# A change to a kernel

A Trainium2 kernel in raw Bass. Each change is traced through the code before it is run; then its result is given, and at the end why.

## The inputs

From the reference program:

~~~python
D_MODEL = 1024
BATCH = 1
SEQ = 512
DEPTH = 1
HEAD_DIM = 64
BLK = 128
NEG_INF = -1e30
SWA_WINDOW = 128
A_Q_HEADS = 4
A_KV_HEADS = 2
A_GROUP = A_Q_HEADS // A_KV_HEADS
A_COLS = (A_Q_HEADS + 2 * A_KV_HEADS) * HEAD_DIM
DILATED_PAIRS = ((128, 1), (512, 4), (2048, 16))
B_N_GROUPS = len(DILATED_PAIRS)
B_HEADS_PER_GROUP = 4
B_HEADS = B_N_GROUPS * B_HEADS_PER_GROUP
B_COLS = 3 * B_HEADS * HEAD_DIM
SEQ_ALIGN = BLK * max(d for _, d in DILATED_PAIRS)
C_HEADS = 8
C_NOPE = 64
C_ROPE = 32
C_V = 64
Q_LORA = 256
KV_LORA = 128
ROPE_THETA = 10000.0
C_COLS = Q_LORA + KV_LORA + C_ROPE
N_IN = A_COLS + B_COLS + C_COLS
D_MIX = A_Q_HEADS * HEAD_DIM + B_HEADS_PER_GROUP * HEAD_DIM + C_HEADS * C_V
N_BUCKETS = 32
MAX_DISTANCE = 2048
N_BIAS_HEADS = A_Q_HEADS + B_HEADS
N_GROUPS = 4
EXPERTS_PER_GROUP = 8
N_EXPERTS = N_GROUPS * EXPERTS_PER_GROUP
TOP_K = 2
D_EXPERT = 256
ROW_BLK = 256
DEEPNORM_ALPHA = (2 * DEPTH) ** 0.25
DEEPNORM_BETA = (8 * DEPTH) ** -0.25
def setup_inputs(seed=0):
    out = dict(first_inputs(seed))
    for name, value in second_inputs(seed + 1).items():
        if name != "x":
            out[name + "_2"] = value
    return out
def setup_inputs(seed=0):
    import zlib
    import numpy as np
    out = dict(_drawn_inputs(seed))
    spreads = {}
    factors = {'sinks': 8.0,
     'rel_bias': 3.714,
     'mla_q_norm': 7.32,
     'mla_kv_norm': 3.995,
     'b_route_group': 4.434,
     'b_route_expert': 3.605,
     'norm_cross_2': 8.0,
     'norm_mem_2': 8.0,
     'norm_ffn_2': 2.768,
     'ev_attn_qk_gain_2': 8.0,
     'ev_mlstm_gain_2': 5.754,
     'od_na_qk_gain_2': 8.0,
     'od_na_rpb_2': 7.076,
     'od_diff_qk_gain_2': 7.369,
     'od_diff_lambda_2': 3.546,
     'od_diff_gain_2': 7.238,
     'ca_qk_gain_2': 8.0}
    for name, (base, spread) in spreads.items():
        noise = np.random.default_rng([zlib.crc32(name.encode()), seed]).standard_normal(out[name].shape)
        drawn = base * np.exp(spread * noise) if base else spread * noise
        out[name] = jnp.asarray(drawn.astype(out[name].dtype))
    for name, factor in factors.items():
        out[name] = (out[name] * factor).astype(out[name].dtype)
    return out
~~~

## The kernel

This version passes the check below. Parts that the changes do not touch are left out, as marked.

~~~python
import math
import numpy as np
import concourse.bass as bass
from concourse import mybir
from contextlib import ExitStack
F32 = mybir.dt.float32
F32R = mybir.dt.float32r
U32 = mybir.dt.uint32
ALU = mybir.AluOpType
ACT = mybir.ActivationFunctionType
AX_X = mybir.AxisListType.X
P = 128
T, D = 512, 1024
NB, KD = T // P, D // P
HD = 64
NEG = -1e30
A_HEADS, A_KV = 4, 2
B_GROUPS, B_HEADS = 3, 4
# ... lines 19 to 21 left out
C_QK = C_NOPE + C_ROPE
# ... lines 23 to 26 left out
N_GROUPS, PER_GROUP = 4, 8
N_EXPERTS, D_EXPERT = N_GROUPS * PER_GROUP, 256
ROWS = 64
N_OVER = (2 * T - 1) // ROWS
N_SLOT_BLOCKS = N_EXPERTS + N_OVER
ALPHA = 2 ** 0.25
GRID_W, NA_ROWS, NA_COLS = 64, 8, 16
# ... lines 34 to 38 left out
MEM = 256
# ... lines 40 to 44 left out
def constant_tables():
# ... lines 46 to 51 left out
    half = np.eye(GRID_W, dtype=f)[::-1]
# ... lines 53 to 67 left out
    def blocks(a):
# ... lines 69 to 79 left out
    names, parts, at, offs = list(out), [], 0, {}
# ... lines 81 to 98 left out
    nb = T5_BUCKETS // 2
# ... lines 100 to 106 left out
def column_layout():
# ... lines 108 to 113 left out
    at, offs = 0, {}
# ... lines 115 to 121 left out
class Tally:
    def __init__(self, sem, step, marks):
        self.sem, self.step, self.marks, self.n = sem, step, marks, 0
    def up(self, *event):
        self.n += self.step
        if event:
            self.marks[event] = (self.sem, self.n)
        return self.sem, self.step
    def note(self, *event):
        self.marks[event] = (self.sem, self.n)
    def now(self):
        return self.sem, self.n
class Quiet:
    def value_load(self, *_, **__):
        return 1
# ... lines 137 to 142 left out
        self.hi, self.lo = hi, lo
class Banks:
    def __init__(self, tiles):
        self.tiles, self.at = tiles, {}
# ... lines 147 to 151 left out
        before, self.freed[b], self.at[key] = self.freed[b], freed, b
# ... lines 153 to 157 left out
    def of(self, *key):
        return self.tiles[self.at.get(key, 0)]
class Region:
    def __init__(self, nc, at, end):
        self.nc, self.at, self.end, self.top = nc, at, end, at
    def tile(self, name, shape, dt=F32):
        size = (int(np.prod(shape[1:])) * 4 + 31) // 32 * 32
        t = self.nc.alloc_sbuf_tensor_at(name, shape, dt, offset=self.at)
        self.at += size
        assert self.at <= self.end, (name, self.at, self.end)
        self.top = max(self.top, self.at)
        return t
    def rest(self):
        return Region(self.nc, self.at, self.end)
class Lane:
    def __init__(self, tag, tallies, gu, down, gathered, stored, banks):
# ... lines 174 to 181 stand in the diff
    with ctx:
        marks, counting, tallies_all = {}, [True], []
        def sem(name):
            return ctx.enter_context(nc.semaphore(name))
        def landing(name):
            return tally_of(sem(name + "_landed"), 16)
# ... lines 188 to 190 left out
        def after(*event):
            if counting[0]:
                return marks.get(event, (TENSOR.sem, 1))
            return marks[event]
        TENSOR, VECTOR, SCALAR, GPSIMD = (tally_of(sem(n + "_done"), 1) for n in ("pe", "dve", "act", "pool"))
        W_IN = [landing(f"raw{i}") for i in range(N_RAW)]
        X_IN, CONST0, CONST1, COLS_IN, ROWS_IN = (landing(n) for n in ("x", "const0", "const1", "cols", "rows"))
        HOT_IN, TAB_IN, HOT2_IN, TAB2_IN, GB_IN, MEM_IN = (landing(n) for n in ("hot", "tab", "hot2", "tab2", "gb", "mem"))
        VECTORS = landing("vectors")
        COPIES = [landing(f"copies{i}") for i in range(4)]
# ... lines 201 to 207 stand in the diff
        main_banks = [ctx.enter_context(nc.psum_tensor(f"bank{i}", [P, 512], F32)) for i in range(8)]
        banks = Banks(main_banks)
        lanes = []
        for tag in ("first", "over"):
# ... lines 212 to 218 stand in the diff
                              Banks(main_banks) if lanes else banks))
        over_left = sem("over_left")
        FIRST, OVER = lanes
        lo_end, hi_end = (nc.sbuf_base + 31) // 32 * 32, nc.sbuf_usable_end // 32 * 32
        kept = Region(nc, lo_end, hi_end)
        n_const = max(a + w for a, w in OFF.values())
        n_col = max(a + w for a, w in COL.values())
        const = kept.tile("const", [P, n_const])
        cols = kept.tile("cols", [P, n_col])
# ... lines 228 to 239 stand in the diff
        hT = Halves(kept.tile("hT_hi", [P, KD, T], F32R), kept.tile("hT_lo", [P, KD, T], F32R))
        w_at = kept.at
        raws = [kept.tile(f"raw{i}", [P, RAW]) for i in range(N_RAW)]
        halves = [Halves(kept.tile(f"w_hi{i}", [P, RAW], F32R), kept.tile(f"w_lo{i}", [P, RAW], F32R)) for i in range(2)]
        stage_at = kept.at
        def region(at=None):
            return Region(nc, stage_at if at is None else at, hi_end)
        def con(name):
            a, w = OFF[name]
            return const[:, a:a + w]
# ... lines 250 to 255 left out
        ident = con("ident")
        n_first = OFF["ident"][1]
        def own(e, tally):
            if tally.n:
                e.wait_ge(*tally.now())
            return e
        def take(pe, key, *freed, hold=False, pool=banks):
            tile, before = pool.next(key, freed, hold)
            for event in before:
                pe.wait_ge(*after(*event))
            return tile
        def product(pe, dst, pairs, *event, tally=TENSOR):
            for i, (w, m) in enumerate(pairs):
                ins = pe.matmul(dst, w, m, start=(i == 0), stop=(i == len(pairs) - 1))
            ins.then_inc(*tally.up(*event))
# ... lines 271 to 279 left out
        def meet(e, stage):
            for name in ENGINES:
                e.wait_ge(*after("end", stage, name))
        stream, linear, split_early = [], {}, {}
        def plan(stage, *tasks, pooled=False, early=0):
            linear[stage] = []
            split_early[stage] = early
            for t, task in enumerate(tasks):
                kt, width = task["kt"], task["width"]
                nk = kt if kt * width <= RAW else RAW // width
# ... lines 290 to 294 left out
        def task(w, c0, width, outs=None, kt=KD, nb=NB, plain=False):
# ... lines 296 to 299 left out
        def load(sp, i):
# ... lines 301 to 303 left out
            t, k0, nk = p["task"], p["k0"], p["nk"]
            place = raw[:, 0:nk * t["width"]].rearrange("p (k n) -> p k n", k=nk)
            for d, w, c0, n in t["cols"]:
                src = w.rearrange("(k p) n -> p k n", p=P)[:, k0:k0 + nk, c0:c0 + n]
# ... lines 308 to 333 left out
        def tensor_linear(pe, stage, inT):
            for i, t, k0, nk in linear[stage]:
# ... lines 336 to 341 left out
                for o, (form, *at) in enumerate(job["outs"]):
                    for k in range(nk):
                        c, first, last = k0 + k, k0 + k == 0, k0 + k == job["kt"] - 1
                        if form == "tok":
                            tok, at_c = slice(at[0] * P, (at[0] + 1) * P), slice(at[1], at[1] + at[2])
                            ins = product3(pe, accs[o][:, 0:at[2]], (inT.hi[:, c, tok], inT.lo[:, c, tok]),
                                           (whi[:, k, at_c], wlo[:, k, at_c]), first, last)
                        else:
                            at_c = slice(at[0], at[0] + P)
                            ins = product3(pe, accs[o][:, 0:at[1]], (whi[:, k, at_c], wlo[:, k, at_c]),
# ... lines 352 to 381 left out
        def scalar_out(a, stage, t, o, dst, scale=None):
            a.wait_ge(*after(stage, "sum", t, o))
            src = banks.of(stage, t, o)[:, 0:dst.shape[-1]]
# ... lines 385 to 388 left out
        def vector_out(v, stage, t, o, dst, scale=None):
            v.wait_ge(*after(stage, "sum", t, o))
            src = banks.of(stage, t, o)[:, 0:dst.shape[-1]]
# ... lines 392 to 395 left out
        def tensor_turn(pe, stage, kt, src, nb=NB):
            for k in range(kt):
                bank = take(pe, (stage, "turned", k), (stage, "lo", k))
                for b in range(nb):
                    ins = pe.transpose(bank[:, b * P:(b + 1) * P], src(b, k), ident)
# ... lines 401 to 415 left out
                    v.tensor_tensor(lo, bank, hi, ALU.subtract).then_inc(*VECTOR.up(stage, "lo", k))
                else:
                    v.scalar_tensor_tensor(lo, bank, gain(k), hi, ALU.mult, ALU.subtract).then_inc(*VECTOR.up(stage, "lo", k))
# ... lines 419 to 480 left out
        def scalar_stack(a, stage, heads, hi, gain=None):
# ... lines 482 to 489 left out
                v.scalar_tensor_tensor(low, banks.of(stage, "turned", h)[HD:, :], 1.0 if gain is None else gain[HD:, :],
                                       low.bitcast(F32), ALU.mult, ALU.subtract).then_inc(*VECTOR.up(stage, "lo", h))
        def vector_stack_keys(v, stage, heads, hi, lo, gain=None):
            for h in heads:
                v.wait_ge(*after(stage, "hi", h))
                v.scalar_tensor_tensor(lo(h), banks.of(stage, "turned", h)[:, :], 1.0 if gain is None else gain,
                                       hi(h).bitcast(F32), ALU.mult, ALU.subtract).then_inc(*VECTOR.up(stage, "lo", h))
# ... lines 497 to 693 left out
        mem = region()
# ... lines 695 to 705 left out
        copies = nc.dram_tensor("bias_copies", (BIAS_HEADS, P, NREL), F32, kind="Internal").ap()
# ... lines 707 to 845 left out
        mem = for_b
        qB = mem.tile("qB", [P, B_GROUPS * B_HEADS, T])
# ... lines 848 to 854 left out
        for n in range(NB):
            k0 = max(n - 1, 0)
            w, far = (n + 1 - k0) * P, (n + 1) * P
            for h in range(B_HEADS):
                sc, bi, vs = [], [], []
                for g_ in range(B_GROUPS):
# ... lines 861 to 863 left out
                    bi.append(bias0[:, h, 256 - w:256] if g_ == 0 else biasB[:, 4 * (g_ - 1) + h, 512 - far:512])
                    vs += [vB[g_][:, b, h * HD:(h + 1) * HD] for b in range(b0, n + 1)]
# ... lines 866 to 876 stand in the diff
            for t in range(5):
                for o in range(4):
                    pe.wait_ge(*after("B", "out", t, o))
            pe.wait_ge(*after("B", "zero"))
# ... lines 881 to 888 left out
        def scalar_b(a):
            def empty(a, t, o):
                if o == 0 and t < B_GROUPS:
                    scalar_queries(a, "B", t, o, *queries_b(t, o))
                elif o % 2 == 0:
                    scalar_out(a, "B", t, o, empty_b(t, o))
            scalar_linear(a, "B", empty)
# ... lines 896 to 901 stand in the diff
                    vector_queries(v, "B", t, o, *queries_b(t, o))
                elif o % 2 == 1:
                    vector_out(v, "B", t, o, empty_b(t, o))
            vector_linear(v, "B", empty)
            v.wait_ge(*after("bias 0"))
            v.wait_ge(*after("bias B"))
            vector_attend(v, attB, lambda v, i: vector_biased(v, attB, i, biases_b[i]),
# ... lines 909 to 914 stand in the diff
        qC = mem.tile("qC", [P, C_HEADS, T])
        kC = mem.tile("kC", [P, C_HEADS, T])
# ... lines 917 to 943 left out
        def tensor_c(pe):
            tensor_linear(pe, "C", hT)
            pe.wait_ge(*after("C", "lat", NB - 1, 1))
            for k in range(3):
                bank = take(pe, ("C", "turned", k), ("C", "latT", k))
                for b in range(NB):
                    ins = pe.transpose(bank[:, b * P:(b + 1) * P], lat[:, b, k * P:(k + 1) * P], ident)
# ... lines 951 to 955 left out
            for b in range(NB):
# ... lines 957 to 964 left out
                for side, src in enumerate((q_tok[b % 2], k_tok[b % 2])):
                    for h0 in (0, 4):
                        bank = take(pe, ("C", "head", b, side, h0), ("C", "headT", b, side, h0))
                        for h in range(4):
                            ins = pe.transpose(bank[0:C_QK, h * P:(h + 1) * P], src[:, h0 + h, :], ident)
# ... lines 970 to 1071 left out
        mem = region()
# ... lines 1073 to 1077 left out
        def gpsimd_o(g):
            meet(g, "C")
            g.dma_start(gb1[:, :, :].rearrange("p a d -> p (a d)"), LN[:, 0:2 * D].to_broadcast([P, 2 * D])).then_inc(*GB_IN.up("gb1"))
        def tensor_o(pe):
            tensor_turn(pe, "yO", KD, y_block)
            pe.wait_ge(*after("yO", "lo", KD - 1))
            tensor_linear(pe, "O", hT)
# ... lines 1085 to 1090 left out
        def vector_o(v):
            vector_turn(v, "yO", KD, hT)
            def empty(v, t, o):
                half = slice(t * 512, (t + 1) * 512)
                v.wait_ge(*after("O", "sum", t, o))
                v.scalar_tensor_tensor(r1[:, o, half], x[:, o, half], ALPHA, banks.of("O", t, o)[:, :], ALU.mult, ALU.add,
                                       accum_out=sums1[:, o, t:t + 1]).then_inc(*VECTOR.up("O", "out", t, o))
            vector_linear(v, "O", empty)
            v.wait_ge(*after("gb1"))
# ... lines 1100 to 1111 stand in the diff
        em = mem.tile("em", [P, NB, NG, PER_GROUP])
        picked = mem.tile("picked", [P, 2, NB, NE])
        grp = mem.tile("grp", [P, NB, NG])
# ... lines 1115 to 1119 left out
        both = mem.tile("both", [P, NB, NE])
        per_e = mem.tile("per_e", [P, 6, NE])
        pair = mem.tile("pair", [P, NE, NE])
# ... lines 1123 to 1174 stand in the diff
            pe.wait_ge(*after("wr lo"))
            pe.wait_ge(*after("route", "lo", KD - 1))
            for b in range(NB):
                bank = take(pe, ("route", b), ("lg", b))
                blk = slice(b * P, (b + 1) * P)
                for k in range(KD):
                    ins = product3(pe, bank[:, 0:NG + NE], (hT.hi[:, k, blk], hT.lo[:, k, blk]),
                                   (wr.hi[:, k, :], wr.lo[:, k, :]), k == 0, k == KD - 1)
                ins.then_inc(*TENSOR.up("route", "sum", b))
            rank = take(pe, ("rank",), ("ranked",))
            total = take(pe, ("total",), ("counted",))
            pe.wait_ge(*after("both"))
            for b in range(NB):
# ... lines 1188 to 1197 stand in the diff
            scalar_turn(a, "route", KD, hT)
            a.wait_ge(*after("wr in"))
            a.copy(wr.hi[:, :, :], wr_raw[:, :, :]).then_inc(*SCALAR.up("wr hi"))
# ... lines 1201 to 1207 left out
        def vector_pick(v, dst, vals, n, best):
# ... lines 1209 to 1211 left out
            own(v, VECTOR).tensor_scalar(c, c, -1e4, 1e4, ALU.mult, ALU.add).then_inc(*VECTOR.up())
            own(v, VECTOR).tensor_tensor(c, c, iota[:, 0:n].unsqueeze(1).to_broadcast([P, NB, n]), ALU.add).then_inc(*VECTOR.up())
            own(v, VECTOR).tensor_reduce(least[:, :], c, AX_X, ALU.min).then_inc(*VECTOR.up())
# ... lines 1215 to 1221 stand in the diff
                            ALU.subtract).then_inc(*VECTOR.up("wr lo"))
            bias = rows[:, ROW_LAYOUT["b_group"][0]:ROW_LAYOUT["b_group"][0] + NG + NE]
            for b in range(NB):
                v.wait_ge(*after("route", "sum", b))
                v.tensor_tensor(lg[:, b, :], banks.of("route", b)[:, 0:NG + NE], bias, ALU.add).then_inc(*VECTOR.up("lg", b))
            vector_pick(v, grp[:, :, :], lg[:, :, 0:NG], NG, top[:, 0, :])
            own(v, VECTOR).tensor_tensor(eg[:, :, :], lg[:, :, 0:NG], last(top[:, 0, :], NG), ALU.subtract).then_inc(*VECTOR.up("eg"))
# ... lines 1229 to 1232 left out
            v.tensor_tensor(em[:, :, :, :], lg[:, :, NG:].rearrange("p b (g e) -> p b g e", g=NG),
                            grp[:, :, :].unsqueeze(3).to_broadcast(wide), ALU.mult).then_inc(*VECTOR.up())
            own(v, VECTOR).tensor_scalar(grp[:, :, :], grp[:, :, :], -1.0, -NEG, ALU.add, ALU.mult).then_inc(*VECTOR.up())
            own(v, VECTOR).tensor_tensor(em[:, :, :, :], em[:, :, :, :],
                                         grp[:, :, :].unsqueeze(3).to_broadcast(wide), ALU.add).then_inc(*VECTOR.up())
# ... lines 1238 to 1266 left out
            own(v, VECTOR).tensor_scalar(over_e[:, :], over_f[:, :], float(NE - 1), None, ALU.min).then_inc(*VECTOR.up())
            v.tensor_copy(over_n[:, :], last_row[:, NE - 1:NE]).then_inc(*VECTOR.up("over"))
            v.tensor_scalar(home, iota, float(ROWS), None, ALU.mult).then_inc(*VECTOR.up())
            v.tensor_scalar(away, first_row, float(ROWS), float((NE - 1) * ROWS), ALU.mult, ALU.add).then_inc(*VECTOR.up())
            own(v, VECTOR).tensor_tensor(away, away, home, ALU.subtract).then_inc(*VECTOR.up())
            ranks = banks.of("rank")[:, 0:NB * NE].rearrange("p (b e) -> p b e", b=NB)
            c = cand[:, :, :]
            own(v, VECTOR).tensor_scalar(c, ranks, float(ROWS), None, ALU.is_ge).then_inc(*VECTOR.up())
            own(v, VECTOR).tensor_tensor(c, c, away.unsqueeze(1).to_broadcast([P, NB, NE]), ALU.mult).then_inc(*VECTOR.up())
            own(v, VECTOR).tensor_tensor(c, c, ranks, ALU.add).then_inc(*VECTOR.up("ranked"))
            own(v, VECTOR).tensor_tensor(c, c, home.unsqueeze(1).to_broadcast([P, NB, NE]), ALU.add).then_inc(*VECTOR.up())
            for i in range(2):
# ... lines 1279 to 1396 stand in the diff
                e.wait_ge(*after(z.tag, "end", t.sem.name))
        def end_lane(z, t):
# ... lines 1399 to 1405 stand in the diff
            with pe.If(used != 0):
                meet_lane(pe, FIRST)
                tensor_experts(pe, OVER)
# ... lines 1409 to 1424 left out
        def vector_moe(v):
# ... lines 1426 to 1429 left out
            with v.If(used != 0):
                meet_lane(v, FIRST)
                vector_experts(v, OVER)
                end_lane(OVER, OVER.V)
                meet_lane(v, OVER)
            v.nop().then_inc(over_left, 1)
# ... lines 1436 to 1456 stand in the diff
        mem = region()
        r2 = mem.tile("r2", [P, NB, D])
        rows0 = mem.tile("rows0", [P, NB, D])
# ... lines 1460 to 1462 left out
        def gpsimd_combine(g):
            g.dma_start(gb2[:, :, :].rearrange("p a d -> p (a d)"), LN[:, 2 * D:4 * D].to_broadcast([P, 2 * D])).then_inc(
                *GB_IN.up("gb2"))
            for b in range(NB):
                for c in range(2):
                    i = c * NB + b
                    g.indirect_dma_start((rows0 if c else y)[:, b, :], None, y_dram,
                                         bass.IndirectOffsetOnAxis(dest[:, i:i + 1], 0)).then_inc(*PICK[i].up("picked", i))
# ... lines 1471 to 1508 left out
        mem = region()
# ... lines 1510 to 1612 left out
        mem = region()
# ... lines 1614 to 1934 left out
        FFN = [Ffn(l) for l in range(2)]
# ... lines 1936 to 2308 left out
        for tally in tallies_all:
# ... lines 2310 to 2330 left out
def arrange(inputs):
# ... lines 2332 to 2356 left out
    pad = PAD_C - (2 * NA_COLS - 1)
    rpb = np.pad(a["od_na_rpb_2"][0], ((0, 0), (0, 0), (pad // 2, pad // 2)))
# ... lines 2359 to 2371 stand in the diff
    }
    for l in range(2):
# ... lines 2374 to 2387 left out
~~~

## The check

Each version is built for the chip and then run in the instruction-level simulator with its race detector on. The run must end, and the outputs must be finite and agree with the reference within bounds. A version can fail by a data race, a semaphore race, a deadlock, NaN or inf, wrong values, a read of memory that it has not written, or a refusal by the build. The simulator fills memory that was never written with NaN and refuses most reads of bytes that still belong to an earlier tile.

## Change 1, to the kernel above

~~~diff
--- before.py
+++ after.py
@@ -174,8 +174,7 @@
         self.tag, (self.T, self.V, self.S, self.G) = tag, tallies
         self.gu, self.down, self.gathered, self.stored, self.banks = gu, down, gathered, stored, banks
 RAW, N_RAW = 2048, 2
-N_GU = N_DOWN = 4
-N_XG, AHEAD, N_YO = 5, 4, 3
+N_RING, N_DOWN, N_HI, N_XG, N_YO = 5, 4, 3, 3, 3
 KV = "k"
 def build(nc, I, OFF, COL, out):
     ctx = ExitStack()
@@ -201,7 +200,7 @@
         BIAS_A, BIAS_0, BIAS_B, T5_VECTORS = (landing(n) for n in ("bias_a", "bias_0", "bias_b", "t5_vectors"))
         T5_COPIES = landing("t5_copies")
         NEAR_IN, T5_IN = ([landing(f"{n}{i}") for i in range(2)] for n in ("near", "t5_"))
-        WR_IN, X_OUT, CLEAR, LIST_IN, REST = (landing(n) for n in ("w_route", "tokens", "cleared", "listed", "rest"))
+        WR_IN, CLEAR = landing("w_route"), landing("cleared")
         SCATTER = [landing(f"scattered{i}") for i in range(8)]
         PICK = [landing(f"picked{i}") for i in range(8)]
         OUT = landing("out")
@@ -212,7 +211,7 @@
             tallies = (TENSOR, VECTOR, SCALAR, GPSIMD)
             if lanes:
                 tallies = [tally_of(sem(f"over_{n}_done"), 1) for n in ("pe", "dve", "act", "pool")]
-            lanes.append(Lane(tag, tallies, [landing(f"{tag}_gate_up{i}") for i in range(N_GU)],
+            lanes.append(Lane(tag, tallies, [landing(f"{tag}_gate_up{i}") for i in range(2 * N_RING)],
                               [landing(f"{tag}_down{i}") for i in range(N_DOWN)],
                               [landing(f"{tag}_xg{i}") for i in range(N_XG)],
                               [landing(f"{tag}_yo{i}") for i in range(N_YO)],
@@ -228,12 +227,12 @@
         rows = kept.tile("rows", [P, N_ROW])
         ones = kept.tile("ones", [P, P])
         x = kept.tile("x", [P, NB, D])
+        y_at = kept.at
         y = kept.tile("y", [P, NB, D])
         gate = kept.tile("gate", [P, 2, NB])
         dest = kept.tile("dest", [P, 2 * NB], U32)
         over_e = kept.tile("over_e", [P, N_OVER], U32)
         over_n = kept.tile("over_n", [P, 1], U32)
-        token_u = kept.tile("token_u", [ROWS, N_SLOT_BLOCKS], U32)
         root = kept.tile("root", [P, 2, 48])
         gates_of = kept.tile("gates_of", [P, NB, 16])
         hT_at = kept.at
@@ -866,11 +865,20 @@
                 jobs.append(dict(scores=sc, v=vs, place=(h * HD, HD)))
                 biases_b.append(bi)
         attB = Attention("B", jobs, probB, turnedB, B_HEADS, stB)
+        x_dram = nc.dram_tensor("rows_in", (N_SLOT_BLOCKS * ROWS, D), F32, kind="Internal").ap()
+        y_dram = nc.dram_tensor("rows_out", (N_SLOT_BLOCKS * ROWS, D), F32, kind="Internal").ap()
         def gpsimd_b(g):
             meet(g, "A")
             pairs = qB.rearrange("p (i two) t -> p i two t", two=2)
             g.memset(pairs[HD:, :, 0, :], 0.0).then_inc(*GPSIMD.up())
             g.memset(pairs[0:HD, :, 1, :], 0.0).then_inc(*GPSIMD.up("B", "zero"))
+            own(g, GPSIMD)
+            g.wait_ge(*after("B", "out", 4, 3))
+            nothing = qB[HD:, 0, :].unsqueeze(1)
+            for rows_of, nb in ((x_dram, N_SLOT_BLOCKS), (y_dram[N_EXPERTS * ROWS:, :], N_OVER)):
+                g.dma_start(rows_of.rearrange("(p b) (h d) -> p (b h) d", p=HD, d=T),
+                            nothing.to_broadcast([HD, nb * D // T, T])).then_inc(*CLEAR.up("cleared"))
+            g.wait_ge(*after("cleared"))
             end("B", "pool")
         def tensor_b(pe):
             tensor_linear(pe, "B", hT)
@@ -896,6 +904,7 @@
             scalar_attend(a, attB, lambda a, i: scalar_biased(a, attB, i), follows="C")
             end("B", "act")
             meet(a, "B")
+            a.wait_ge(*after("cleared"))
         def vector_b(v):
             def empty(v, t, o):
                 if o == 1 and t < B_GROUPS:
@@ -909,6 +918,7 @@
                           lambda v, n: vector_head_out(v, attB, n, invB, y[:, n, 256:512], HD), follows="C")
             end("B", "dve")
             meet(v, "B")
+            v.wait_ge(*after("cleared"))
         mem = region()
         lat = mem.tile("lat", [P, NB, C_COLS])
         latT = mem.tile("latT", [P, 3, T])
@@ -1100,12 +1110,26 @@
             vector_norm(v, "n1", r1, sums1[:, :, :], stage1[:, 0:NB], stage1[:, NB:2 * NB], gb1[:, 0, :], gb1[:, 1, :])
             end("O", "dve")
         NE, NG = N_EXPERTS, N_GROUPS
-        x_dram = nc.dram_tensor("tokens", (T, D), F32, kind="Internal").ap()
-        token_of = nc.dram_tensor("token_of_row", (N_SLOT_BLOCKS * ROWS, 1), F32, kind="Internal").ap()
-        y_dram = nc.dram_tensor("expert_rows", (N_SLOT_BLOCKS * ROWS, D), F32, kind="Internal").ap()
+        GU, DOWN = KD * 2 * D_EXPERT, 2 * D
         mem = region(w_at)
-        gu_tiles = [mem.tile(f"gate_up{i}", [P, KD * 2 * D_EXPERT]) for i in range(N_GU)]
-        down_tiles = [mem.tile(f"down{i}", [P, 2 * D]) for i in range(N_DOWN)]
+        ring_at = [w_at + i * GU * 4 for i in range(N_RING)]
+        gu_raw = [region(at).tile(f"gate_up{i}", [P, GU]) for i, at in enumerate(ring_at)]
+        gu_lo = [region(at).tile(f"gate_up_lo{i}", [P, GU], F32R) for i, at in enumerate(ring_at)]
+        mem = region(w_at + N_RING * GU * 4)
+        down_tiles = [mem.tile(f"down{i}", [P, DOWN]) for i in range(N_DOWN)]
+        gu_hi = [mem.tile(f"gate_up_hi{i}", [P, GU // 2], F32R) for i in range(N_HI - 1)]
+        mem = region(hT_at)
+        xg = [mem.tile(f"xg{i}", [ROWS, D]) for i in range(N_XG)]
+        xgT = [mem.tile(f"xgT{i}", [P, KD, 2, ROWS], F32R) for i in range(2)]
+        gsum = mem.tile("gsum", [ROWS, 2 * D_EXPERT])
+        hid = mem.tile("hid", [ROWS, D_EXPERT])
+        hidT = [mem.tile(f"hidT{i}", [P, 2 * ROWS]) for i in range(2)]
+        gu_hi.append(mem.tile(f"gate_up_hi{N_HI - 1}", [P, GU // 2], F32R))
+        assert mem.at <= w_at
+        mem = region(y_at)
+        yo = [mem.tile(f"yo{i}", [ROWS, D]) for i in range(N_YO)]
+        gu_low = mem.tile("gu_low", [ROWS, 2 * D_EXPERT])
+        mem = region(y_at)
         wr_raw = mem.tile("wr_raw", [P, KD, NG + NE])
         wr = Halves(mem.tile("wr_hi", [P, KD, NG + NE], F32R), mem.tile("wr_lo", [P, KD, NG + NE], F32R))
         lg = mem.tile("lg", [P, NB, NG + NE])
@@ -1123,52 +1147,60 @@
         over = mem.tile("over", [P, N_OVER, NE])
         over_f = mem.tile("over_f", [P, N_OVER])
         dest_f = mem.tile("dest_f", [P, 2, NB])
-        zrow = mem.tile("zrow", [N_SLOT_BLOCKS, ROWS])
-        back = mem.tile("back", [N_SLOT_BLOCKS, ROWS])
+        assert mem.at <= y_at + NB * D * 4
         iota = con("iota")
-        def expert_source(w, e):
-            return w[e].rearrange("o (k p) n -> p (o k) n", p=P)
-        def sync_expert(sp, lane, j, e):
-            gu = gu_tiles[j % N_GU].rearrange("p (k n) -> p k n", k=KD)
-            down = down_tiles[j % N_DOWN].rearrange("p (k n) -> p k n", k=2)
-            if j - N_GU >= lane.blocks[0]:
-                sp.wait_ge(*after(lane.tag, "gu read", j - N_GU))
-            sp.dma_start(gu[:, :, 0:D_EXPERT], expert_source(I["w_gate"], e)).then_inc(*lane.gu[j % N_GU].up())
-            sp.dma_start(gu[:, :, D_EXPERT:], expert_source(I["w_up"], e)).then_inc(*lane.gu[j % N_GU].up(lane.tag, "gu in", j))
-            if j - N_GU >= lane.blocks[0]:
-                sp.wait_ge(*after(lane.tag, "down read", j - N_GU))
-            sp.dma_start(down, expert_source(I["w_down"], e)).then_inc(*lane.down[j % N_DOWN].up(lane.tag, "down in", j))
+        def sync_gate_up(sp, z, j, e):
+            for h in range(2):
+                c = slice(h * GU // 2, (h + 1) * GU // 2)
+                src = I["w_experts"][e, h].rearrange("o p n -> p (o n)")
+                sp.dma_start(gu_raw[j % N_RING][:, c], src).then_inc(*z.gu[j % N_RING * 2 + h].up(z.tag, "gu in", j, h))
+        def sync_down(sp, z, j, e):
+            src = I["w_experts"][e, 2].rearrange("o p n -> p (o n)")
+            sp.dma_start(down_tiles[j % N_DOWN][:, :], src).then_inc(*z.down[j % N_DOWN].up(z.tag, "down in", j))
+        def sync_rows(sp, z, j):
+            if j - N_XG >= z.blocks[0]:
+                sp.wait_ge(*after(z.tag, "xg read", j - N_XG))
+            sp.dma_start(xg[j % N_XG][:, :], x_dram[j * ROWS:(j + 1) * ROWS, :]).then_inc(*z.gathered[j % N_XG].up(z.tag, "gathered", j))
+        def sync_experts(sp, z, expert):
+            for j in z.blocks:
+                if j + N_RING <= z.blocks[-1]:
+                    e = expert(j + N_RING)
+                    sp.wait_ge(*after(z.tag, "gu read", j, 1))
+                    sync_gate_up(sp, z, j + N_RING, e)
+                if j + N_DOWN <= z.blocks[-1]:
+                    e = expert(j + N_DOWN)
+                    sp.wait_ge(*after(z.tag, "down read", j))
+                    sync_down(sp, z, j + N_DOWN, e)
+                if j + N_XG <= z.blocks[-1]:
+                    sync_rows(sp, z, j + N_XG)
+                for half in range(2):
+                    sp.wait_ge(*after(z.tag, "yo", j, half))
+                sp.dma_start(y_dram[j * ROWS:(j + 1) * ROWS, :], yo[j % N_YO][:, :]).then_inc(
+                    *z.stored[j % N_YO].up(z.tag, "stored", j))
+            for i in range(N_YO):
+                sp.wait_ge(*z.stored[i].now())
         def sync_route(sp):
-            meet(sp, "O")
+            sp.wait_ge(*after("yO", "turned", KD - 1))
             sp.dma_start(wr_raw[:, :, :], I["w_route"].rearrange("(k p) n -> p k n", p=P)).then_inc(*WR_IN.up("wr in"))
-            for j in range(NE):
-                sync_expert(sp, FIRST, j, slice(j, j + 1))
+            sp.wait_ge(*after("end", "O", "pe"))
+            for j in range(N_RING):
+                if j == 2:
+                    meet(sp, "O")
+                sync_gate_up(sp, FIRST, j, slice(j, j + 1))
+            for j in range(N_DOWN):
+                sync_down(sp, FIRST, j, slice(j, j + 1))
+            for i in range(2 * NB):
+                sp.wait_ge(*after("scattered", i))
+            for j in range(N_XG):
+                sync_rows(sp, FIRST, j)
         def gpsimd_route(g):
             end("O", "pool")
-            meet(g, "O")
-            g.dma_start(x_dram.rearrange("(b p) d -> p b d", p=P), x[:, :, :]).then_inc(*X_OUT.up("x out"))
-            g.wait_ge(*after("zrow"))
-            g.dma_start(token_of.rearrange("(b p) o -> b (p o)", p=ROWS), zrow[:, :]).then_inc(*CLEAR.up("cleared"))
-            rest = y_dram[NE * ROWS:, :]
-            for r0 in range(0, N_OVER * ROWS, T):
-                nb = min(NB, (N_OVER * ROWS - r0) // P)
-                g.dma_start(rest[r0:r0 + nb * P, :].rearrange("(b p) d -> p b d", p=P), x[:, 0:nb, :]).then_inc(*REST.up())
-                left = min(T, N_OVER * ROWS - r0) - nb * P
-                if left:
-                    g.dma_start(rest[r0 + nb * P:r0 + nb * P + left, :], x[0:left, 0, :]).then_inc(*REST.up())
-            REST.note("rest out")
             g.wait_ge(*after("cleared"))
             g.wait_ge(*after("dest"))
             for i in range(2 * NB):
-                g.indirect_dma_start(token_of, bass.IndirectOffsetOnAxis(dest[:, i:i + 1], 0),
-                                     con("token")[:, i % NB:i % NB + 1], None).then_inc(*SCATTER[i].up("scattered", i))
-            for i in range(2 * NB):
-                g.wait_ge(*after("scattered", i))
-            g.dma_start(back[:, :], token_of.rearrange("(b p) o -> b (p o)", p=ROWS)).then_inc(*LIST_IN.up("listed"))
+                g.indirect_dma_start(x_dram, bass.IndirectOffsetOnAxis(dest[:, i:i + 1], 0),
+                                     x[:, i % NB, :], None).then_inc(*SCATTER[i].up("scattered", i))
             end("route", "pool")
-            g.wait_ge(*after("tokens"))
-            g.wait_ge(*after("x out"))
-            g.wait_ge(*after("rest out"))
         def tensor_route(pe):
             meet(pe, "O")
             tensor_turn(pe, "route", KD, x_block)
@@ -1188,10 +1220,6 @@
                 product(pe, rank[:, b * NE:(b + 1) * NE],
                         [(con("before"), both[:, b, :])] + [(ones[:, :], both[:, m, :]) for m in range(b)], "rank", b)
             product(pe, total[:, 0:NE], [(ones[:, :], both[:, m, :]) for m in range(NB)], "total")
-            bank = take(pe, ("list",), ("tokens",))
-            pe.wait_ge(*after("listed"))
-            pe.transpose(bank[0:ROWS, 0:N_SLOT_BLOCKS], back[:, :],
-                         ident[0:N_SLOT_BLOCKS, 0:N_SLOT_BLOCKS]).then_inc(*TENSOR.up("list"))
             end("route", "pe")
         def scalar_route(a):
             meet(a, "O")
@@ -1215,7 +1243,6 @@
             own(v, VECTOR).tensor_tensor(dst, c, last(least[:, :], n), ALU.is_equal).then_inc(*VECTOR.up())
         def vector_route(v):
             meet(v, "O")
-            v.memset(zrow[:, :], 0.0).then_inc(*VECTOR.up("zrow"))
             vector_turn(v, "route", KD, hT)
             v.wait_ge(*after("wr hi"))
             v.tensor_tensor(wr.lo[:, :, :], wr_raw[:, :, :], wr.hi[:, :, :].bitcast(F32),
@@ -1279,118 +1306,144 @@
                 own(v, VECTOR).tensor_tensor(both[:, :, :], c, picked[:, i], ALU.mult).then_inc(*VECTOR.up())
                 own(v, VECTOR).tensor_reduce(dest_f[:, i, :], both[:, :, :], AX_X, ALU.add).then_inc(*VECTOR.up())
             own(v, VECTOR).tensor_copy(dest[:, :], dest_f[:, :, :].rearrange("p c b -> p (c b)")).then_inc(*VECTOR.up("dest"))
-            v.wait_ge(*after("list"))
-            v.tensor_copy(token_u[:, :], banks.of("list")[0:ROWS, 0:N_SLOT_BLOCKS]).then_inc(*VECTOR.up("tokens"))
             end("route", "dve")
-        mem = region(hT_at)
-        xg = [mem.tile(f"xg{i}", [ROWS, D]) for i in range(3)]
-        xgT = [mem.tile(f"xgT{i}", [P, KD * ROWS]) for i in range(2)]
-        yo = [mem.tile(f"yo{i}", [ROWS, D]) for i in range(N_YO)]
-        sg = mem.tile("sg", [ROWS, D_EXPERT])
-        hid = [mem.tile(f"hid{i}", [ROWS, D_EXPERT]) for i in range(2)]
-        hidT = [mem.tile(f"hidT{i}", [P, 2 * ROWS]) for i in range(2)]
-        assert mem.at <= w_at
-        mem = Region(nc, w_at + 24 * 4096, hi_end)
-        mem.at += (12 * 1024)
-        xg += [mem.tile(f"xg{i}", [ROWS, D]) for i in range(3, N_XG)]
-        def gather(g, z, j):
-            if j - N_XG >= z.blocks[0]:
-                g.wait_ge(*after(z.tag, "xg read", j - N_XG))
-            g.indirect_dma_start(xg[j % N_XG][:, :], None, x_dram, bass.IndirectOffsetOnAxis(token_u[:, j:j + 1], 0)).then_inc(
-                *z.gathered[j % N_XG].up(z.tag, "gathered", j))
-        def gpsimd_experts(g, z):
-            for j in z.blocks[0:AHEAD]:
-                gather(g, z, j)
-            for j in z.blocks:
-                if j + AHEAD <= z.blocks[-1]:
-                    gather(g, z, j + AHEAD)
-                if j > z.blocks[0]:
-                    gpsimd_store(g, z, j - 1)
-            gpsimd_store(g, z, z.blocks[-1])
-            for i in range(N_YO):
-                g.wait_ge(*z.stored[i].now())
-        def gpsimd_store(g, z, j):
-            g.wait_ge(*after(z.tag, "yo", j, 0))
-            g.wait_ge(*after(z.tag, "yo", j, 1))
-            g.dma_start(y_dram[j * ROWS:(j + 1) * ROWS, :], yo[j % N_YO][:, :]).then_inc(*z.stored[j % N_YO].up(z.tag, "stored", j))
-        def tensor_rows(pe, z, j, name, src, n, *ready):
-            bank = take(pe, (z.tag, name, j), (z.tag, name + "T", j), pool=z.banks)
-            pe.wait_ge(*after(z.tag, *ready))
-            for k in range(n):
-                ins = pe.transpose(bank[:, k * ROWS:(k + 1) * ROWS], src[:, k * P:(k + 1) * P], ident[0:ROWS, 0:ROWS])
-            ins.then_inc(*z.T.up(z.tag, name, j))
         def tensor_xg(pe, z, j):
-            tensor_rows(pe, z, j, "xg read", xg[j % N_XG], KD, "gathered", j)
+            bank = take(pe, (z.tag, "xg", j), (z.tag, "xg lo", j), pool=z.banks)
+            pe.wait_ge(*after(z.tag, "gathered", j))
+            for k in range(KD):
+                ins = pe.transpose(bank[:, k * ROWS:(k + 1) * ROWS], xg[j % N_XG][:, k * P:(k + 1) * P], ident[0:ROWS, 0:ROWS])
+            ins.then_inc(*z.T.up(z.tag, "xg read", j))
+        def tensor_hid(pe, z, j):
+            bank = take(pe, (z.tag, "hid", j), (z.tag, "hidT", j), pool=z.banks)
+            pe.wait_ge(*after(z.tag, "hid", j))
+            for k in range(2):
+                ins = pe.transpose(bank[:, k * ROWS:(k + 1) * ROWS], hid[:, k * P:(k + 1) * P], ident[0:ROWS, 0:ROWS])
+            ins.then_inc(*z.T.up(z.tag, "hid read", j))
+        def tensor_gate_up(pe, z, j):
+            bank = take(pe, (z.tag, "gu", j), (z.tag, "gsum", j), pool=z.banks)
+            pe.wait_ge(*after(z.tag, "xg lo", j))
+            nk = KD // 2
+            for h in range(2):
+                pe.wait_ge(*after(z.tag, "gu lo", j, h))
+                lo = gu_lo[j % N_RING][:, h * GU // 2:(h + 1) * GU // 2].rearrange("p (k n) -> p k n", k=nk)
+                hi = gu_hi[(2 * j + h) % N_HI][:, :].rearrange("p (k n) -> p k n", k=nk)
+                for k in range(nk):
+                    rows_of = xgT[j % 2][:, h * nk + k].rearrange("p a r -> p (a r)")
+                    pe.matmul(bank[:, :], rows_of, hi[:, k, :], start=(h + k == 0), stop=False)
+                    ins = pe.matmul(bank[:, :], rows_of, lo[:, k, :], start=False, stop=(h == 1 and k == nk - 1))
+                ins.then_inc(*z.T.up(z.tag, "gu read", j, h))
         def tensor_down(pe, z, j):
             w = down_tiles[j % N_DOWN].rearrange("p (k n) -> p k n", k=2)
             for half in range(2):
                 c = slice(half * 512, (half + 1) * 512)
                 bank = take(pe, (z.tag, "y", j, half), (z.tag, "yo", j, half), pool=z.banks)
                 pe.wait_ge(*after(z.tag, "down in", j))
-                pe.wait_ge(*after(z.tag, "hid readT", j))
+                pe.wait_ge(*after(z.tag, "hidT", j))
                 product(pe, bank[0:ROWS, :], [(hidT[j % 2][:, k * ROWS:(k + 1) * ROWS], w[:, k, c]) for k in range(2)],
                         z.tag, "y", j, half, tally=z.T)
             z.T.note(z.tag, "down read", j)
         def tensor_experts(pe, z):
             first, end_ = z.blocks[0], z.blocks[-1]
             tensor_xg(pe, z, first)
+            tensor_gate_up(pe, z, first)
+            tensor_xg(pe, z, first + 1)
             for j in z.blocks:
-                w = gu_tiles[j % N_GU].rearrange("p (k n) -> p k n", k=KD)
-                bank = take(pe, (z.tag, "gu", j), (z.tag, "hid", j), pool=z.banks)
-                pe.wait_ge(*after(z.tag, "gu in", j))
-                pe.wait_ge(*after(z.tag, "xg readT", j))
-                product(pe, bank[0:ROWS, :], [(xgT[j % 2][:, k * ROWS:(k + 1) * ROWS], w[:, k, :]) for k in range(KD)],
-                        z.tag, "gu read", j, tally=z.T)
                 if j < end_:
-                    tensor_xg(pe, z, j + 1)
-                if j > first:
-                    tensor_down(pe, z, j - 1)
-                tensor_rows(pe, z, j, "hid read", hid[j % 2], 2, "hid", j)
-            tensor_down(pe, z, end_)
+                    tensor_gate_up(pe, z, j + 1)
+                tensor_hid(pe, z, j)
+                if j + 2 <= end_:
+                    tensor_xg(pe, z, j + 2)
+                tensor_down(pe, z, j)
+        def scalar_halves(a, z, j):
+            for h in range(2):
+                a.wait_ge(*after(z.tag, "gu in", j, h))
+                if 2 * j + h - N_HI >= 2 * z.blocks[0]:
+                    a.wait_ge(*after(z.tag, "gu read", *divmod(2 * j + h - N_HI, 2)))
+                a.copy(gu_hi[(2 * j + h) % N_HI][:, :], gu_raw[j % N_RING][:, h * GU // 2:(h + 1) * GU // 2]).then_inc(
+                    *z.S.up(z.tag, "gu hi", j, h))
+        def vector_halves(v, z, j):
+            for h in range(2):
+                c = slice(h * GU // 2, (h + 1) * GU // 2)
+                v.wait_ge(*after(z.tag, "gu hi", j, h))
+                v.tensor_tensor(gu_lo[j % N_RING][:, c], gu_raw[j % N_RING][:, c], gu_hi[(2 * j + h) % N_HI][:, :].bitcast(F32),
+                                ALU.subtract).then_inc(*z.V.up(z.tag, "gu lo", j, h))
+        def rows_turned(z, j):
+            return z.banks.of(z.tag, "xg", j)[:, :].rearrange("p (k r) -> p k r", k=KD)
         def scalar_experts(a, z):
             first, end_ = z.blocks[0], z.blocks[-1]
             def turned(j):
                 a.wait_ge(*after(z.tag, "xg read", j))
                 if j - 2 >= first:
-                    a.wait_ge(*after(z.tag, "gu read", j - 2))
-                a.copy(xgT[j % 2][:, :], z.banks.of(z.tag, "xg read", j)[:, :]).then_inc(*z.S.up(z.tag, "xg readT", j))
-            def rows_out(j):
+                    a.wait_ge(*after(z.tag, "gu read", j - 2, 1))
+                a.copy(xgT[j % 2][:, :, 0, :], rows_turned(z, j)).then_inc(*z.S.up(z.tag, "xg hi", j))
+            def low_rows(j):
+                a.wait_ge(*after(z.tag, "gu read", j, 1))
+                if j > first:
+                    a.wait_ge(*after(z.tag, "gsum", j - 1))
+                a.copy(gu_low[:, :], z.banks.of(z.tag, "gu", j)[ROWS:, :]).then_inc(*z.S.up(z.tag, "gu low", j))
+            def silu(j):
+                a.wait_ge(*after(z.tag, "gsum", j))
+                gate_of = gsum[:, 0:D_EXPERT]
+                a.activation(gate_of, gate_of, ACT.Silu).then_inc(*z.S.up(z.tag, "silu", j))
+            scalar_halves(a, z, first)
+            turned(first)
+            scalar_halves(a, z, first + 1)
+            low_rows(first)
+            turned(first + 1)
+            silu(first)
+            for j in z.blocks:
+                if j + 2 <= end_:
+                    scalar_halves(a, z, j + 2)
+                a.wait_ge(*after(z.tag, "hid read", j))
+                if j - 2 >= first:
+                    a.wait_ge(*after(z.tag, "y", j - 2, 1))
+                a.copy(hidT[j % 2][:, :], z.banks.of(z.tag, "hid", j)[:, 0:2 * ROWS]).then_inc(*z.S.up(z.tag, "hidT", j))
+                if j < end_:
+                    low_rows(j + 1)
+                if j + 2 <= end_:
+                    turned(j + 2)
+                if j < end_:
+                    silu(j + 1)
                 a.wait_ge(*after(z.tag, "y", j, 0))
                 if j - N_YO >= first:
                     a.wait_ge(*after(z.tag, "stored", j - N_YO))
                 a.copy(yo[j % N_YO][:, 0:512], z.banks.of(z.tag, "y", j, 0)[0:ROWS, :]).then_inc(*z.S.up(z.tag, "yo", j, 0))
-            turned(first)
-            for j in z.blocks:
-                a.wait_ge(*after(z.tag, "gu read", j))
-                if j > first:
-                    a.wait_ge(*after(z.tag, "hid", j - 1))
-                a.activation(sg[:, :], z.banks.of(z.tag, "gu", j)[0:ROWS, 0:D_EXPERT], ACT.Silu).then_inc(*z.S.up(z.tag, "sg", j))
-                if j < end_:
-                    turned(j + 1)
-                if j > first:
-                    rows_out(j - 1)
-            rows_out(end_)
         def vector_experts(v, z):
             first, end_ = z.blocks[0], z.blocks[-1]
-            def rows_out(j):
+            def turned(j):
+                v.wait_ge(*after(z.tag, "xg hi", j))
+                if j - 2 >= first:
+                    v.wait_ge(*after(z.tag, "gu read", j - 2, 1))
+                v.tensor_tensor(xgT[j % 2][:, :, 1, :], rows_turned(z, j), xgT[j % 2][:, :, 0, :].bitcast(F32),
+                                ALU.subtract).then_inc(*z.V.up(z.tag, "xg lo", j))
+            def sums(j):
+                v.wait_ge(*after(z.tag, "gu low", j))
+                bank = z.banks.of(z.tag, "gu", j)
+                own(v, z.V).tensor_tensor(gsum[:, :], bank[0:ROWS, :], gu_low[:, :], ALU.add).then_inc(*z.V.up(z.tag, "gsum", j))
+            def hidden_rows(j):
+                v.wait_ge(*after(z.tag, "silu", j))
+                if j > first:
+                    v.wait_ge(*after(z.tag, "hid read", j - 1))
+                v.tensor_tensor(hid[:, :], gsum[:, 0:D_EXPERT], gsum[:, D_EXPERT:], ALU.mult).then_inc(*z.V.up(z.tag, "hid", j))
+            vector_halves(v, z, first)
+            turned(first)
+            vector_halves(v, z, first + 1)
+            sums(first)
+            turned(first + 1)
+            hidden_rows(first)
+            for j in z.blocks:
+                if j + 2 <= end_:
+                    vector_halves(v, z, j + 2)
+                if j < end_:
+                    sums(j + 1)
+                if j + 2 <= end_:
+                    turned(j + 2)
+                if j < end_:
+                    hidden_rows(j + 1)
                 v.wait_ge(*after(z.tag, "y", j, 1))
                 if j - N_YO >= first:
                     v.wait_ge(*after(z.tag, "stored", j - N_YO))
                 v.tensor_copy(yo[j % N_YO][:, 512:], z.banks.of(z.tag, "y", j, 1)[0:ROWS, :]).then_inc(*z.V.up(z.tag, "yo", j, 1))
-            for j in z.blocks:
-                v.wait_ge(*after(z.tag, "sg", j))
-                if j - 2 >= first:
-                    v.wait_ge(*after(z.tag, "hid read", j - 2))
-                v.tensor_tensor(hid[j % 2][:, :], sg[:, :], z.banks.of(z.tag, "gu", j)[0:ROWS, D_EXPERT:],
-                                ALU.mult).then_inc(*z.V.up(z.tag, "hid", j))
-                if j > first:
-                    rows_out(j - 1)
-                v.wait_ge(*after(z.tag, "hid read", j))
-                if j - 2 >= first:
-                    v.wait_ge(*after(z.tag, "y", j - 2, 1))
-                v.tensor_copy(hidT[j % 2][:, :], z.banks.of(z.tag, "hid read", j)[:, 0:2 * ROWS]).then_inc(
-                    *z.V.up(z.tag, "hid readT", j))
-            rows_out(end_)
         FIRST.blocks, OVER.blocks = list(range(NE)), list(range(NE, N_SLOT_BLOCKS))
         def meet_lane(e, z):
             for t in (z.T, z.V, z.S):
@@ -1399,7 +1452,6 @@
             t.note(z.tag, "end", t.sem.name)
         def tensor_moe(pe):
             meet(pe, "route")
-            pe.wait_ge(*after("tokens"))
             tensor_experts(pe, FIRST)
             end_lane(FIRST, TENSOR)
             used = pe.value_load(over_n[0:1, 0:1], min_val=0, max_val=N_OVER)
@@ -1436,21 +1488,26 @@
             v.wait_ge(over_left, 5)
         def gpsimd_moe(g):
             meet(g, "route")
-            gpsimd_experts(g, FIRST)
             used = g.value_load(over_n[0:1, 0:1], min_val=0, max_val=N_OVER)
             with g.If(used != 0):
-                meet_lane(g, FIRST)
-                gpsimd_experts(g, OVER)
                 meet_lane(g, OVER)
             g.nop().then_inc(over_left, 1)
             g.wait_ge(over_left, 5)
         def sync_moe(sp):
+            sync_experts(sp, FIRST, lambda j: slice(j, j + 1))
             meet_lane(sp, FIRST)
             used = sp.value_load(over_n[0:1, 0:1], min_val=0, max_val=N_OVER)
             with sp.If(used != 0):
-                for j in OVER.blocks:
-                    e = sp.value_load(over_e[0:1, j - NE:j - NE + 1], min_val=0, max_val=NE - 1)
-                    sync_expert(sp, OVER, j, bass.DynSlice(e, 1))
+                def expert(j):
+                    return bass.DynSlice(sp.value_load(over_e[0:1, j - NE:j - NE + 1], min_val=0, max_val=NE - 1), 1)
+                for j in OVER.blocks[0:N_RING]:
+                    e = expert(j)
+                    sync_gate_up(sp, OVER, j, e)
+                    if j - NE < N_DOWN:
+                        sync_down(sp, OVER, j, e)
+                for j in OVER.blocks[0:N_XG]:
+                    sync_rows(sp, OVER, j)
+                sync_experts(sp, OVER, expert)
                 meet_lane(sp, OVER)
             sp.nop().then_inc(over_left, 1)
             sp.wait_ge(over_left, 5)
@@ -2359,13 +2416,17 @@
     at = np.arange(GRID_W)
     near = np.stack([rpb[:, 1 - r:1 - r + NA_X][:, :, at[None] - at[:, None] + GRID_W - 1] for r in range(2)])
     near = near.transpose(0, 3, 1, 2, 4).reshape(P, rpb.shape[0], NA_X * GRID_W)
+    n_e = a["w_expert_gate"].shape[1]
+    gate_up = np.concatenate([a["w_expert_gate"][0], a["w_expert_up"][0]], 2).reshape(n_e, 2, KD // 2, P, -1)
+    down = a["w_expert_down"][0].reshape(n_e, 1, 2, P, -1)
+    experts = np.concatenate([w.transpose(0, 1, 3, 2, 4).reshape(n_e, -1, P, RAW) for w in (gate_up, down)], 1)
     m = {
         "tables": tables, "hot": hot, "hot2": hot2, "columns": columns, "rows": rows,
         "ln_rows": np.concatenate([a[k].ravel() for k in ("ln1_g", "ln1_b", "ln2_g", "ln2_b")])[None],
         "x": a["x"][0], "w_in": a["w_in"][0], "w_out": a["w_out"][0], "rel_bias": a["rel_bias"],
         "w_uq": a["w_uq"][0], "w_ukv": a["w_ukv"][0],
         "w_route": np.concatenate([a["w_route_group"][0], a["w_route_expert"][0].transpose(1, 0, 2).reshape(D, -1)], 1),
-        "w_gate": a["w_expert_gate"][0], "w_up": a["w_expert_up"][0], "w_down": a["w_expert_down"][0],
+        "w_experts": experts,
         "mem": a["mem_2"][0], "t5": a["t5_table_2"], "near": near,
         "ev_w_in": a["ev_w_in_2"][0], "ev_w_out": a["ev_w_out_2"][0],
         "od_w_in": a["od_w_in_2"][0], "od_w_out": a["od_w_out_2"][0],
~~~

### Trace

1. Hunks in order.
 - Constants: N_RING 5, N_DOWN 4, N_HI 3, N_XG 3, N_YO 3.
 - Semaphores: X_OUT, LIST_IN, REST removed; each lane now has 10+4+3+3 landings, previously 4+4+5+3.
 - Kept memory: `y_at` added, `token_u` removed.
 - Stage B: `rows_in`, `rows_out` DRAM tensors are cleared from `qB`; scalar and vector wait on "cleared".
 - Tiles: ring, `gu_lo` on the same bytes as `gu_raw`, `gu_hi`, and `xg` in the hT area; `yo`, `gu_low` and the route tiles in y.
 - Sync takes over row reads and stores; gpsimd scatters x rows.
 - PE, scalar and vector expert loops are rewritten with hi/lo halves.
 - MoE entry and exit; host packing of `w_experts`.

2. Space. GU = 8·512 = 4096 elements, 16384 bytes. The hT area is 2·8·512·4 = 32768 bytes. Its contents: xg 3·4096 = 12288; xgT 2·4096 = 8192 (20480); gsum 2048 (22528); hid 1024 (23552); hidT 2·512 (24576); gu_hi 8192 (32768). `assert mem.at <= w_at` holds with equality. In y (16384 bytes): yo 12288 + gu_low 2048 = 14336. Printed route tiles: wr 3·1152 = 3456, lg 576, em 512, picked 1024, grp 64, both 512, per_e 768, pair 4096, over 1920, over_f 64, dest_f 32, total 13024. Five omitted lines have 3360 bytes. The ring area takes 80 + 32 + 16 = 128 KiB from `w_at`, where the old layout reached 96+12+8 = 116 KiB. The constants' widths are not printed, so the total cannot be formed; this is a remaining risk of refusal.

3. Clearing. `x_dram` has 47·64 rows; `(p b) (h d)` with p=64, d=512 gives [64, 94, 512], and the source count is 47·1024/512 = 94. The rest of y_dram is 960 rows, giving 30. Source `qB[HD:, 0, :]` is in the first memset (`pairs[HD:, :, 0, :]`), and `own(g, GPSIMD)` waits for both memsets. Whether a query writer touches that half lies in omitted helpers. CLEAR reaches 32, the final mark, so no partial wait exists. Is `qB` overwritten during the read? Stage C's scalar and vector wait "cleared"; PE writes only PSUM, and gpsimd waits itself.

4. Early writes. `wr_raw` lands on y. The last printed readers are the yO transposes, and sync waits ("yO","turned",KD-1). Ring slots 0 and 1 cover w_at to +32 KiB; raws and halves together span 48 KiB, stage tiles start after. Waiting on PE's O end covers the weight reads and, through them, the splits. `if j == 2: meet(sp, "O")` precedes the slots that reach r1 and other stage tiles. The other route tiles follow each engine's meet on O.

5. Scatter. gpsimd no longer meets O. Does x still have an ordered writer? It waits "dest", on VECTOR, whose stream first met O; closed. Sync waits all eight "scattered" before writing xg over hT. "dest" follows every `lg`, hence all route matmuls reading hT.

6. Host layout. gate_up concatenates to [32,1024,512], reshapes to [32,2,4,128,512], transposes and becomes [32,2,128,2048]. Half h, chunk k is K-tile 4h+k, matching `xgT[j % 2][:, h * nk + k]`. Down gives [32,1,128,2048]. Index 2 is down, as `sync_down` reads.

7. Arithmetic. The stationary operand is [128,128], 64 hi rows then 64 lo rows; moving is [128,512]; the output is exactly one bank. Partitions 0:64 receive hi·(whi+wlo) and 64:128 lo·(whi+wlo). Only h=0,k=0 has start, so all 16 products accumulate. Scalar copies partitions 64: to `gu_low` at 0:64, then vector adds `bank[0:ROWS, :]`. That is one PSUM input, as the Trainium skill's PSUM page requires. All starts are at 0 or 64. The f32r operands are written through F32R tiles.

8. Ring. In `vector_halves` the output aliases `gu_raw` at identical offsets, elementwise. Scalar has already read it because vector waits "gu hi". Reload of slot j%5 waits "gu read", j, 1, which follows both gu_lo writes. gu_hi index 3 (block 1, h=1) takes slot 0 and waits divmod(0,2) = (0,0); index 5 takes slot 2 and waits (1,0); index 63 waits index 60 = (30,0). Each gu read implies vector's read of that slot. In-flight DMAs use separate per-half semaphores, so no count can be filled by another.

9. Start-up cycle? Scalar: halves 0, turned 0, then block 1 h=1 waits gu read(0,0). PE needs xg lo 0 and gu lo(0,0). Vector produces both before it needs block 1. low_rows(0), sums(0), then PE's xg 1, turned(1), silu(0), hidden_rows(0) all proceed. Trip 0: scalar's block 2 h=1 waits gu read(1,0), first in PE's trip; its inputs are ready. hid read 0 then leads to hidT, low_rows(1), sums(1), turned(2), silu(1), hidden_rows(1), then y. Middle trip 10 waits gu read(11,0) similarly. At 30 the halves and turns stop; at 31 only hid and down remain. No cycle.

10. PSUM. If Banks rotates over eight (its body is omitted), takes are xg0, gu0, xg1, gu1, hid0, xg2, y00, y01, then gu2 reuses xg0's bank after xg lo 0. y10 reuses gu1's after gsum 1, produced in vector's trip 0; hid2 waits yo(0,0), from scalar's trip 0. None depends on a later take. Cross-engine reads are serial: xg hi before xg lo, gu low before gsum.

11. Single buffers. gsum: sums(j+1) follows hidden_rows(j) on vector, which waited silu j, and `own(v, z.V)` waits its own read. gu_low waits gsum j-1. hid waits hid read j-1. hidT waits y(j-2,1). xgT waits gu read(j-2,1) on both writers. yo waits stored j-3 on both writers, so one stored semaphore never carries two stores.

12. Sync order. Trip j waits gu read j, down read j and yo j. Before that wait blocks trip j, gate/up through j+4, down through j+3 and rows through j+2 have been issued. PE trip j needs gate/up j+1, rows j+2 and down j; closed. At the end, stored values of all three are awaited.

13. Overflow. `meet_lane` does not include sync's stores. Can OVER's yo(32), slot 2, meet the FIRST store of block 29? OVER work needs its gu loads, which sync issues after `sp.wait_ge(*z.stored[i].now())`; closed transitively. Index j+5 stops at 46, over_e column 14 of 15. Sync now loads 5+10+11 = 26 register values against 15; how registers are reused is not printed, a small refusal risk.

14. Exit. A nop signals dispatch only, by the Trainium skill's PSUM page. gpsimd later overwrites y, where yo and gu_low lived. `over_left` at 5 includes sync's nop, which comes after its waits on the stores and on all three lane ends. Data completion is therefore covered.

15. Weighing. No certain fault follows. The riskiest new access is the xg load over hT before the route meet, closed by the "scattered" waits in `sync_route`. Residual risks are the unseen SBUF total, register use, and omitted helper lines. The forecast is a pass.

Verdict before the run: it passes the check (chance of passing: 80 in 100).

### Result

The version passed the check.

## Why change 1 passed

A near version failed with a data race:

~~~text
RaceCondition: Single-core race (core 0)
WRITE(stB_96) without proper synchronization with prior op READ(zeros_98) that updates None to 16, but this WRITE only waited on None >= 0. The prior op is SDMA packets on SWDGE queue 0 (qPoolDynamic) engines 0,1,2,3,4,5,6,7,8,9,10,11,12,13,14,15 (#18 on engine 0).
Prior Instruction I-22237 :  PL DMACopy wait:S[dve_done]>=102 out=[dt.float32@rows_in_set:[[256, 11776], [1, 1], [1, 256]]] in=[dt.float32@zeros_98_set:[[256, 128], [0, 92], [1, 256]]] queue=qPoolDynamic mode=Copy oob_is_err=True cce_op=AluOpType.bypass single_packet=False ant_dge_precooked=False  update:S[cleared_landed]+=16
[cut]
~~~

From that version to this one:

~~~diff
--- before.py
+++ after.py
@@ -866,5 +866,4 @@
                 biases_b.append(bi)
         attB = Attention("B", jobs, probB, turnedB, B_HEADS, stB)
-        zeros = region(hi_end - 1024).tile("zeros", [P, 256])
         x_dram = nc.dram_tensor("rows_in", (N_SLOT_BLOCKS * ROWS, D), F32, kind="Internal").ap()
         y_dram = nc.dram_tensor("rows_out", (N_SLOT_BLOCKS * ROWS, D), F32, kind="Internal").ap()
@@ -874,19 +873,10 @@
             g.memset(pairs[HD:, :, 0, :], 0.0).then_inc(*GPSIMD.up())
             g.memset(pairs[0:HD, :, 1, :], 0.0).then_inc(*GPSIMD.up("B", "zero"))
-            own(g, GPSIMD).memset(zeros[:, :], 0.0).then_inc(*GPSIMD.up("zeros"))
-            g.wait_ge(*after("zeros"))
+            own(g, GPSIMD)
             g.wait_ge(*after("B", "out", 4, 3))
-            n = N_SLOT_BLOCKS * ROWS // P
-            width = zeros.shape[1]
-            g.dma_start(x_dram[0:n * P, :].rearrange("(p b) (h d) -> p (b h) d", p=P, d=width),
-                        zeros[:, :].unsqueeze(1).to_broadcast([P, n * D // width, width])).then_inc(*CLEAR.up())
-            g.dma_start(x_dram[n * P:, :].rearrange("p (h d) -> p h d", d=width),
-                        zeros[0:N_SLOT_BLOCKS * ROWS - n * P, :].unsqueeze(1).to_broadcast(
-                            [N_SLOT_BLOCKS * ROWS - n * P, D // width, width])).then_inc(*CLEAR.up())
-            half = N_OVER * ROWS // 2
-            for r0 in (0, half):
-                g.dma_start(y_dram[N_EXPERTS * ROWS + r0:, :][0:half, :].rearrange("(p b) (h d) -> p (b h) d", b=4, d=width),
-                            zeros[0:half // 4, :].unsqueeze(1).to_broadcast([half // 4, 4 * D // width, width])).then_inc(
-                                *CLEAR.up("cleared"))
+            nothing = qB[HD:, 0, :].unsqueeze(1)
+            for rows_of, nb in ((x_dram, N_SLOT_BLOCKS), (y_dram[N_EXPERTS * ROWS:, :], N_OVER)):
+                g.dma_start(rows_of.rearrange("(p b) (h d) -> p (b h) d", p=HD, d=T),
+                            nothing.to_broadcast([HD, nb * D // T, T])).then_inc(*CLEAR.up("cleared"))
             g.wait_ge(*after("cleared"))
             end("B", "pool")
@@ -915,4 +905,5 @@
             end("B", "act")
             meet(a, "B")
+            a.wait_ge(*after("cleared"))
         def vector_b(v):
             def empty(v, t, o):
@@ -928,4 +919,5 @@
             end("B", "dve")
             meet(v, "B")
+            v.wait_ge(*after("cleared"))
         mem = region()
         lat = mem.tile("lat", [P, NB, C_COLS])
~~~

The clear now reads `qB[HD:, 0, :]`. The easiest place to break is the life of those bytes while the two DMAs still read them.

The near version read `zeros`, placed by hand at `hi_end - 1024`. Its message pairs the first clear's READ(zeros_98), whose `[0, 92]` repeat matches 23·1024/256, with WRITE(stB_96). The bytes of `stB`, a stage B attention tile, evidently overlapped that patch. Its writer waited on nothing from `cleared_landed`. The rule comes from the message: a compute engine's write over bytes that a DMA reads must be ordered after that DMA's completion.

Using `qB` removes the hand-placed alias. The needed half comes from the printed memset, covered by `own(g, GPSIMD)`. The wait on `("B", "out", 4, 3)` stands in both versions.

Reuse in stage C is held by the new `a.wait_ge(*after("cleared"))` and `v.wait_ge(*after("cleared"))`. `meet` alone likely does not suffice: CLEAR is a separate tally from GPSIMD, so a pool mark that records GPSIMD's count is already met by the memsets. The body of `end` is left out. Dropping only these two waits was not run.

On a chip. No chip run of this version is shown, and a pass in the simulator leaves that open.

The trace in hindsight. The forecast was right. Step 3 decided it: it follows the zero source to its memset and closes its reuse with the scalar and vector waits on "cleared". It does not explain why `meet` falls short and does not mention sync as a possible writer of those bytes. Step 15 ranks the `xg` load over hT as riskiest; the near run shows the clear's source was a place that really broke.

Recounted: 13024 bytes of printed route tiles, 94 and 30 repeats, CLEAR at 32, 16 products, 26 register loads.

The pass settles for the build the SBUF total of step 2 and the register use of step 13. Step 3's unseen query writers and step 10's eight-bank rotation rested on left-out lines; the run reported no fault there.

To carry over. When a background DMA clear takes its zeros from SBUF, list every tile that shares the source bytes, and check that each later writer is ordered after the DMA's completion, for example by its own wait on the DMA's semaphore or through another engine's, not only after the issuing engine's compute count.
